# A change to a kernel

A Trainium2 kernel in Tile for eight cores. Each change is traced through the code before it is run; then its result is given, and at the end why.

## The inputs

From the reference program:

~~~python
D_MODEL = 2048
BATCH = 1
SEQ = 256
DEPTH = 1
HEAD_DIM = 64
N_Q_HEADS = 16
N_KV_HEADS = 4
Q_PER_KV = N_Q_HEADS // N_KV_HEADS
ATTN_WIDTH = N_Q_HEADS * HEAD_DIM
KV_WIDTH = N_KV_HEADS * HEAD_DIM
WINDOW = 128
BLOCK = 128
NUM_BUCKETS = 32
MAX_EXACT = NUM_BUCKETS // 2
MAX_DISTANCE = 128
CONV_CHANNELS = D_MODEL // 2
CONV_WIDTH = 31
D_FF = ((8 * D_MODEL + 3 * 256 - 1) // (3 * 256)) * 256
EPS = 1e-6
IN_SIZES = [ATTN_WIDTH, KV_WIDTH, KV_WIDTH, CONV_CHANNELS, CONV_CHANNELS, D_MODEL, D_MODEL]
IN_WIDTH = sum(IN_SIZES)
IN_SPLITS = [int(s) for s in np.cumsum(IN_SIZES)[:-1]]
N_MOD = 6
kernel_name = "hybrid_swa_sink_conformer_conv_gated_block"
_drawn_inputs = setup_float32
def setup_float32(seed: int = 0) -> dict:
    key = jax.random.key(0)
    ks = jax.random.split(key, 24)
    nrm = lambda k, shape, s: jax.random.normal(k, shape, jnp.float32) * s
    d = D_MODEL
    return {
        "x": nrm(ks[0], (BATCH, SEQ, d), 1.0),
        "c": nrm(ks[1], (BATCH, d), 1.0),
        "w_ada": nrm(ks[2], (DEPTH, d, N_MOD * d), 0.5 * d ** -0.5),
        "b_ada": nrm(ks[3], (DEPTH, N_MOD * d), 0.02),
        "norm_mix_g": 1.0 + nrm(ks[4], (DEPTH, d), 0.02),
        "w_in": nrm(ks[5], (DEPTH, d, IN_WIDTH), d ** -0.5),
        "q_norm_g": 1.0 + nrm(ks[6], (DEPTH, HEAD_DIM), 0.02),
        "k_norm_g": 1.0 + nrm(ks[7], (DEPTH, HEAD_DIM), 0.02),
        "attn_sinks": nrm(ks[8], (DEPTH, N_Q_HEADS), 0.5),
        "rel_bias": nrm(ks[9], (NUM_BUCKETS, N_Q_HEADS), 0.5),
        "w_attn_out": nrm(ks[10], (DEPTH, ATTN_WIDTH, d), ATTN_WIDTH ** -0.5),
        "conv_w": nrm(ks[11], (DEPTH, CONV_WIDTH, CONV_CHANNELS), CONV_WIDTH ** -0.5),
        "conv_b": nrm(ks[12], (DEPTH, CONV_CHANNELS), 0.02),
        "conv_ln_g": 1.0 + nrm(ks[13], (DEPTH, CONV_CHANNELS), 0.02),
        "conv_ln_b": nrm(ks[14], (DEPTH, CONV_CHANNELS), 0.02),
        "w_conv_out": nrm(ks[15], (DEPTH, CONV_CHANNELS, d), CONV_CHANNELS ** -0.5),
        "w_mix_out": nrm(ks[16], (DEPTH, d, d), d ** -0.5),
        "norm_ffn_g": 1.0 + nrm(ks[17], (DEPTH, d), 0.02),
        "w_ffn_in": nrm(ks[18], (DEPTH, d, 2 * D_FF), d ** -0.5),
        "w_ffn_out": nrm(ks[19], (DEPTH, D_FF, d), D_FF ** -0.5),
    }
def setup_float32(seed=0):
    import zlib
    import numpy as np
    out = dict(_drawn_inputs(seed))
    spreads = {}
    factors = {'b_ada': 2.994,
     'norm_mix_g': 8.0,
     'q_norm_g': 8.0,
     'k_norm_g': 8.0,
     'attn_sinks': 139.947,
     'rel_bias': 3.959,
     'conv_b': 8.0,
     'conv_ln_g': 29.52,
     'conv_ln_b': 30.882,
     'norm_ffn_g': 8.0}
    for name, (base, spread) in spreads.items():
        noise = np.random.default_rng([zlib.crc32(name.encode()), seed]).standard_normal(out[name].shape)
        drawn = base * np.exp(spread * noise) if base else spread * noise
        out[name] = __import__('jax').numpy.asarray(drawn.astype(out[name].dtype))
    for name, factor in factors.items():
        out[name] = (out[name] * factor).astype(out[name].dtype)
    return out
def setup_inputs():
    return {k: jnp.asarray(v).astype(jnp.bfloat16) for k, v in setup_float32(0).items()}
~~~

## The kernel

This version passes the check below. Lines that stand in the diff are not repeated here, as marked.

~~~python
import math
import numpy as np
import ml_dtypes
import concourse.bass as bass
import concourse.tile as tile
from concourse import mybir
F32 = mybir.dt.float32
BF = mybir.dt.bfloat16
ACT = mybir.ActivationFunctionType
ALU = mybir.AluOpType
AX = mybir.AxisListType
D = 2048
NCORE = 8
FF = 5632
FS = FF // NCORE
EPS = 1e-6
ALL8 = ("core_a", "core_b", "hbm")
NEG = -1e30
# ... lines 19 to 25 stand in the diff
        "rel_bias": last2,
        "conv_w": (None, None, ALL8),
        "conv_b": last2,
        "conv_ln_g": last2,
        "conv_ln_b": last2,
        "w_attn_out": (None, None, ALL8),
        "w_conv_out": (None, None, ALL8),
        "w_mix_out": (None, None, ALL8),
        "w_ffn_out": (None, None, ALL8),
    }
def _buckets():
    n = np.arange(128)
    nf = np.maximum(n, 1).astype(np.float32)
    large = 16 + (np.log(nf / np.float32(16)) / np.float32(math.log(128 / 16)) * np.float32(16)).astype(np.int32)
    large = np.minimum(large, 31)
    return np.where(n < 16, n, large)
def _constants():
    ident = np.eye(128, dtype=np.float32)
    anti = ident[::-1]
    hot = np.zeros((128, 384), np.float32)
    bk = _buckets()
    for j in range(384):
        dist = 255 - j
        if 0 <= dist < 128:
# ... lines 50 to 64 stand in the diff
        tc.sbuf_pool(name="ap", bufs=1) as ap,
        tc.sbuf_pool(name="tp", bufs=2) as tp,
        tc.psum_pool(name="pp", bufs=6) as pp,
        tc.psum_pool(name="ps", bufs=2) as ps,
    ):
        pid = sp.partition_id()
        inflight = []
        def stream(dst, src):
            ins_ = sp.dma_start(out=dst, in_=src)
            if len(inflight) >= 4:
                tc.add_manual_dep(
                    ins_.ins, inflight[-4].ins.name,
                    mybir.DependencyInfo(mybir.DependencyClass.Sync, mybir.DependencyReason.DATA),
                    reason="stream depth",
                )
# ... lines 80 to 112 stand in the diff
                stream(wada[s][:, 4 * k4:4 * k4 + 4, :],
                       kview(ada_src[:, bass.ds(pid * 256 + s * D, 256)], 512 * k4, 512))
# ... lines 115 to 124 stand in the diff
        for k4 in range(4):
# ... lines 126 to 131 stand in the diff
                for j, c0 in enumerate((1024, 1280)):
                    stream(wqkv[:, 4 * k4 - 4:4 * k4 + 4, 128 + 64 * j:192 + 64 * j],
                           kview(win[:, bass.ds((pid // 2) * 64 + c0, 64)], 512 * k4 - 512, 1024))
# ... lines 135 to 169 stand in the diff
        uall = ap.tile([128, 8, 256], BF, name="uall")
        asend = ap.tile([128, 256], BF, name="asend")
        aall = ap.tile([128, 8, 256], BF, name="aall")
        msend = [ap.tile([128, 256], BF, name=f"msend{h}") for h in range(2)]
        mall = [ap.tile([128, 8, 256], BF, name=f"mall{h}") for h in range(2)]
        x1send = ap.tile([128, 2, 257], BF, name="x1send")
        x1all = ap.tile([128, 8, 2, 257], BF, name="x1all")
# ... lines 177 to 183 stand in the diff
        xflat = x1all[:].rearrange("p r k f -> p (r k f)")
        oall = [xflat[:, 2048 * t:2048 * t + 2048].rearrange("p (r f) -> p r f", r=8) for t in range(2)]
        identb = cb[:, 0:128]
# ... lines 187 to 192 stand in the diff
        pool.memset(mhalf[:], -0.5)
        cmean = ap.tile([8, 2], F32, name="cmean")
        dve.memset(cmean[:, 0:1], 1.0 / 1024)
        dve.memset(cmean[:, 1:2], 1.0 / 2048)
        upad = ap.tile([128, 286], BF, name="upad")
        pool.memset(upad[:], 0.0)
        dve.memset(rb[32:33, :], 1.0)
        rinvb = ap.tile([128, 257], F32, name="rinvb")
# ... lines 201 to 236 stand in the diff
            dve.tensor_scalar(lnh[:], PT[:, 64:66], 0.5, None, op0=ALU.mult)
# ... lines 238 to 245 stand in the diff
            dve.tensor_copy(brow[:], pb[:])
            pool.dma_start(out=fscr[:, :], in_=brow[:])
            bias = ap.tile([128, 2, 256], BF, name="bias")
            for h in range(2):
# ... lines 250 to 367 stand in the diff
            lcol = ap.tile([128, 4], F32, name="lcol")
            dve.tensor_copy(lcol[:], pcol[:])
            lv = ap.tile([128, 4], F32, name="lv")
            dve.tensor_tensor(lv[:, 0:2], lcol[:, 0:2], lcol[:, 0:2], op=ALU.mult)
            dve.tensor_tensor(lv[:, 0:2], lcol[:, 2:4], lv[:, 0:2], op=ALU.subtract)
# ... lines 373 to 382 stand in the diff
            dve.tensor_tensor(z[:], vs[:, 0:256], pln[:, 0:256], op=ALU.mult)
            dve.tensor_tensor(z[:], z[:], pln[:, 256:512], op=ALU.add)
            dve.tensor_scalar(z[:], z[:], lnh[:, 0:1], lnh[:, 1:2], op0=ALU.mult, op1=ALU.add)
            tz = ap.tile([128, 256], F32, name="tz")
# ... lines 387 to 400 stand in the diff
            for hf in range(2):
                tok = slice(128 * hf, 128 * hf + 128)
                for kk in range(2):
                    fs = slice(128 * kk, 128 * kk + 128)
                    py = pp.tile([128, 256], F32, name="py", tag="acc")
                    for i, (w, src) in enumerate(((wao, aall), (wco, uall))):
                        for r in range(8):
                            pe.matmul(py[:, 128 * i:128 * i + 128], w[:, r, fs], src[:, r, tok], start=(r == 0), stop=(r == 7))
                    mt = tp.tile([128, 256], F32, name="mt")
                    for i in range(2):
                        dve.scalar_tensor_tensor(mt[:, 128 * i:128 * i + 128], tg[:, i, 256 * kk + 128 * hf:256 * kk + 128 * hf + 128],
                                                 1.0, py[:, 128 * i:128 * i + 128], op0=ALU.add, op1=ALU.mult)
# ... lines 413 to 419 stand in the diff
            for hf in range(2):
                tok = slice(128 * hf, 128 * hf + 128)
                so = 0 if hf == 0 else 129
                pr1 = ps.tile([1, 128], F32, name="pr1", tag="sm")
                for kk in range(2):
                    fs = slice(128 * kk, 128 * kk + 128)
                    pm = pp.tile([128, 128], F32, name="pmix", tag="acc")
                    for k in range(16):
                        pe.matmul(pm[:], wmix[:, k, fs], mall[hf][:, k // 2, 128 * (k % 2):128 * (k % 2) + 128],
                                  start=(k == 0), stop=(k == 15))
                    dve.scalar_tensor_tensor(x1[:, kk, tok], pm[:], gt2[:, kk:kk + 1], xT[:, kk, tok], op0=ALU.mult, op1=ALU.add)
                    act.activation(x1send[:, kk, so:so + 128], x1[:, kk, tok], ACT.Copy, scale=Af[:, kk:kk + 1])
                lo, hi = (0, 129) if hf == 0 else (129, 257)
                gather(x1all[:, :, :, lo:hi], x1send[:, :, lo:hi], "R p k f -> S p R k f")
                for kk in range(2):
                    sqx = tp.tile([128, 128], F32, name="sqx")
                    act.activation(sqx[:], x1[:, kk, tok], ACT.Square)
                    pe.matmul(pr1[:], onesf[:, 0:1], sqx[:], start=(kk == 0), stop=(kk == 1))
                dve.tensor_copy(r1row[hf][:], pr1[:])
                gather(r1all[hf][:], r1row[hf][:], "R p f -> S (R p) f")
            r1c = ap.tile([128, 4], F32, name="r1c")
            for hf in range(2):
                prc = ps.tile([128, 1], F32, name="prc", tag="sm")
                pe.matmul(prc[:], r1all[hf][:], cmean[:, 1:2], start=True, stop=True)
                dve.tensor_scalar(r1c[:, hf:hf + 1], prc[:], EPS, None, op0=ALU.add)
                rsqrt_pool(r1c[:, 2 + hf:3 + hf], r1c[:, hf:hf + 1], 1, "r1c")
                rdg = tp.tile([128, 128], F32, name="rdg")
                dve.tensor_scalar(rdg[:], identf, r1c[:, 2 + hf:3 + hf], None, op0=ALU.mult)
                prb_ = ps.tile([128, 128], F32, name="prb_", tag="sm")
                pe.matmul(prb_[:], onesf[:], rdg[:], start=True, stop=True)
# ... lines 450 to 477 stand in the diff
                dve.tensor_scalar(gdg[:, kk, :], identf, mods[:, 5, kk:kk + 1], None, op0=ALU.mult)
            pgt = ps.tile([128, 256], F32, name="pgt", tag="sm")
            pe.matmul(pgt[:], onesf[:], gdg[:].rearrange("p a b -> p (a b)"), start=True, stop=True)
            gtb = ap.tile([128, 256], F32, name="gtb")
            act.copy(gtb[:], pgt[:])
            x1n = ap.tile([128, 2, 256], F32, name="x1n")
            for t in range(2):
                px = ps.tile([128, 256], F32, name="px", tag="sm")
                for kk in range(2):
# ... lines 487 to 508 stand in the diff
~~~

## The check

Each version is built for the chip and then run in the instruction-level simulator with its race detector on. The run must end, and the outputs must be finite and agree with the reference within bounds. A version can fail by a data race, a semaphore race, a deadlock, NaN or inf, wrong values, a read of memory that it has not written, or a refusal by the build. The simulator fills memory that was never written with NaN and refuses most reads of bytes that still belong to an earlier tile. Tile gives a tile its slot at its first write; tiles of one tag take their slots in the order in which the code first writes them, while other ready work may be reordered; a deadlock over slots is found when the kernel is built. The race detector takes semaphore waits and drains, with what follows from them, as order. Queue order serves between TensorE's matmuls and transposes, except in the row-tile case below; on another engine it does not order a compute instruction's write after an earlier compute instruction's read, whatever the distance. It also counts as data races, when nothing orders them, two engines on one PSUM bank and 32-partition quadrant, reads included; two matmuls from different row tiles of one tiling mode into one bank and quadrant; and two Pool instructions in which different Q7 cores both read or both write the same 16 partitions, the cores being counted from each operand's start partition. A wait on an engine's compute instruction covers its earlier compute instructions. Most reads of SBUF or PSUM bytes last written under another tensor's name are refused, padding included.

## Change 1, to the kernel above

~~~diff
--- before.py
+++ after.py
@@ -19,7 +19,6 @@
 def input_shard_spec():
     last2 = (None, ALL8)
     return {
-        "x": (None, None, ALL8),
         "norm_mix_g": last2,
         "norm_ffn_g": last2,
         "attn_sinks": last2,
@@ -50,15 +49,14 @@
             hot[bk[dist], j] = 1.0
         else:
             hot[32, j] = NEG
-    return np.concatenate([ident, anti, hot], axis=1).astype(ml_dtypes.bfloat16), ident
+    return np.concatenate([ident, anti, hot], axis=1).astype(ml_dtypes.bfloat16)
 def kernel(tc, ins, outs):
     nc = tc.nc
     out = outs[0]
     pe, dve, act, pool, sp = nc.tensor, nc.vector, nc.scalar, nc.gpsimd, nc.sync
     groups = [list(range(NCORE))]
-    cbf, cf32 = _constants()
+    cbf = _constants()
     cbf_d = nc.inline_tensor(cbf, name="cbf")
-    cf32_d = nc.inline_tensor(cf32, name="cf32")
     fscr = nc.dram_tensor("fscr", [2, 384], BF)
     with (
         tc.sbuf_pool(name="wp", bufs=1) as wp,
@@ -80,33 +78,46 @@
             inflight.append(ins_)
         def kview(src, rows0, rows):
             return src[rows0:rows0 + rows, :].rearrange("(k p) c -> p k c", p=128)
-        xs = ap.tile([128, 2, 256], BF, name="xs")
-        sp.dma_start(out=xs[:], in_=ins["x"][0].rearrange("(t p) c -> p t c", p=128))
-        P = ap.tile([68, 128], BF, name="P")
-        act.dma_start(out=P[0:16, :], in_=ins["c"].rearrange("o (k p) -> (o k) p", p=128))
+        ada_off = {1: 0, 0: 8192, 2: 61440, 4: 69632, 3: 77824, 5: 69632}
+        xf = wp.tile([128, 2, 2048], BF, name="xf", offset=77824)
+        xnT = wp.tile([128, 16, 256], BF, name="xnT", offset=61440)
+        xsrc = ins["x"][0].rearrange("(t p) c -> t p c", p=128)
+        for t in range(2):
+            for q in range(2):
+                sp.dma_start(out=xf[:, t, 1024 * q:1024 * q + 1024], in_=xsrc[t, :, 1024 * q:1024 * q + 1024])
+        P1 = ap.tile([32, 128], BF, name="P1")
+        P2 = ap.tile([36, 128], BF, name="P2")
+        act.dma_start(out=P1[0:16, :], in_=ins["c"].rearrange("o (k p) -> (o k) p", p=128))
+        cb = ap.tile([128, 640], BF, name="cb")
+        act.dma_start(out=cb[:, 0:128], in_=cbf_d[:, 0:128])
+        act.dma_start(out=P1[28:30, :], in_=ins["norm_mix_g"].rearrange("o (k p) -> (o k) p", p=128))
+        act.dma_start(out=P1[30:32, :], in_=ins["norm_ffn_g"].rearrange("o (k p) -> (o k) p", p=128))
         sp.dma_start(
-            out=P[16:28, :].rearrange("(s h) p -> s h p", h=2) if False else P[16:28, :],
+            out=P1[16:28, :],
             in_=ins["b_ada"].rearrange("o (s d) -> (o s) d", s=6)[:, bass.ds(pid * 256, 256)].rearrange("s (h p) -> s h p", p=128),
         )
-        cb = ap.tile([128, 640], BF, name="cb")
-        act.dma_start(out=cb[:], in_=cbf_d[:, :])
-        cf = ap.tile([128, 128], F32, name="cf")
-        act.dma_start(out=cf[:], in_=cf32_d[:, :])
-        act.dma_start(out=P[28:30, :], in_=ins["norm_mix_g"].rearrange("o (k p) -> (o k) p", p=128))
-        act.dma_start(out=P[30:32, :], in_=ins["norm_ffn_g"].rearrange("o (k p) -> (o k) p", p=128))
-        act.dma_start(out=P[32:63, :], in_=ins["conv_w"][0])
-        act.dma_start(out=P[63:64, :], in_=ins["conv_b"][:, :])
-        act.dma_start(out=P[64:65, :], in_=ins["conv_ln_g"][:, :])
-        act.dma_start(out=P[65:66, :], in_=ins["conv_ln_b"][:, :])
+        st = ap.tile([128, 2, 2], F32, name="st")
+        for t in range(2):
+            ja = tp.tile([128, 1024], BF, name="junk")
+            act.activation(ja[:], xf[:, t, 0:1024], ACT.Square, accum_out=st[:, t, 0:1])
+            jd = tp.tile([128, 1024], BF, name="junk")
+            dve.scalar_tensor_tensor(jd[:], xf[:, t, 1024:2048], 1.0, xf[:, t, 1024:2048], op0=ALU.mult, op1=ALU.mult,
+                                     accum_out=st[:, t, 1:2])
+        act.dma_start(out=P2[0:31, :], in_=ins["conv_w"][0])
+        act.dma_start(out=P2[31:32, :], in_=ins["conv_b"][:, :])
+        act.dma_start(out=P2[32:33, :], in_=ins["conv_ln_g"][:, :])
+        act.dma_start(out=P2[33:34, :], in_=ins["conv_ln_b"][:, :])
         for h in range(2):
-            act.dma_start(out=P[66:67, 64 * h:64 * h + 64], in_=ins["q_norm_g"][:, :])
-            act.dma_start(out=P[67:68, 64 * h:64 * h + 64], in_=ins["k_norm_g"][:, :])
+            act.dma_start(out=P2[34:35, 64 * h:64 * h + 64], in_=ins["q_norm_g"][:, :])
+            act.dma_start(out=P2[35:36, 64 * h:64 * h + 64], in_=ins["k_norm_g"][:, :])
         rb = ap.tile([33, 2], BF, name="rb")
         act.dma_start(out=rb[0:32, :], in_=ins["rel_bias"][:, :], allow_slow_non_contiguous=True)
         snk = ap.tile([128, 2], BF, name="snk")
-        act.dma_start(out=snk[:], in_=ins["attn_sinks"].broadcast_to([128, 2]) if False else ins["attn_sinks"][0:1, :].to_broadcast([128, 2]))
-        ada_off = {1: 0, 0: 8192, 2: 63488, 4: 71680, 3: 79872, 5: 71680}
-        wada = {s: wp.tile([128, 16, 256], BF, name=f"wada{s}", offset=ada_off[s]) for s in (1, 0, 2, 4, 3)}
+        act.dma_start(out=snk[:], in_=ins["attn_sinks"][0:1, :].to_broadcast([128, 2]))
+        act.dma_start(out=cb[:, 128:640], in_=cbf_d[:, 128:640])
+        cf = ap.tile([128, 128], F32, name="cf")
+        xs = ap.tile([128, 2, 256], BF, name="xs")
+        wada = {s: wp.tile([128, 16, 256], BF, name=f"wada{s}", offset=ada_off[s]) for s in (1, 0)}
         ada_src = ins["w_ada"][0]
         def load_ada(s):
             for k4 in range(4):
@@ -115,10 +126,10 @@
         wcab = wp.tile([128, 16, 256], BF, name="wcab", offset=16384)
         wqkv = wp.tile([128, 16, 256], BF, name="wqkv", offset=24576)
         diag = wp.tile([128, 31, 128], BF, name="diag", offset=32768)
-        wg = [wp.tile([128, 16, 256], BF, name=f"wg{i}", offset=47104 + 8192 * i) for i in range(2)]
-        wco = wp.tile([128, 8, 256], BF, name="wco", offset=88064)
-        wao = wp.tile([128, 8, 256], BF, name="wao", offset=92160)
-        wmix = wp.tile([128, 16, 256], BF, name="wmix", offset=96256)
+        wg = [wp.tile([128, 16, 256], BF, name=f"wg{i}", offset=45056 + 8192 * i) for i in range(2)]
+        wco = wp.tile([128, 8, 256], BF, name="wco", offset=86016)
+        wao = wp.tile([128, 8, 256], BF, name="wao", offset=90112)
+        wmix = wp.tile([128, 16, 256], BF, name="wmix", offset=94208)
         win = ins["w_in"][0]
         load_ada(1)
         load_ada(0)
@@ -126,6 +137,7 @@
             for j, c0 in enumerate((1536, 2560)):
                 stream(wcab[:, 4 * k4:4 * k4 + 4, 128 * j:128 * j + 128],
                        kview(win[:, bass.ds(pid * 128 + c0, 128)], 512 * k4, 512))
+        sp.dma_start(out=xs[:], in_=ins["x"][0][:, bass.ds(pid * 256, 256)].rearrange("(t p) c -> p t c", p=128))
         for k4 in range(4):
             stream(wqkv[:, 4 * k4:4 * k4 + 4, 0:128], kview(win[:, bass.ds(pid * 128, 128)], 512 * k4, 512))
             if k4 % 2 == 1:
@@ -135,35 +147,41 @@
         for i, c0 in enumerate((3584, 5632)):
             for k4 in range(4):
                 stream(wg[i][:, 4 * k4:4 * k4 + 4, :], kview(win[:, bass.ds(pid * 256 + c0, 256)], 512 * k4, 512))
-        for w, nm in ((wco, "w_conv_out"), (wao, "w_attn_out")):
-            for k4 in range(2):
-                stream(w[:, 4 * k4:4 * k4 + 4, :], kview(ins[nm][0], 512 * k4, 512))
-        load_ada(2)
-        for k4 in range(4):
-            stream(wmix[:, 4 * k4:4 * k4 + 4, :], kview(ins["w_mix_out"][0], 512 * k4, 512))
-        load_ada(4)
-        load_ada(3)
+        def stream_mid():
+            for s in (2, 4, 3):
+                wada[s] = wp.tile([128, 16, 256], BF, name=f"wada{s}", offset=ada_off[s])
+            for w, nm in ((wco, "w_conv_out"), (wao, "w_attn_out")):
+                for k4 in range(2):
+                    stream(w[:, 4 * k4:4 * k4 + 4, :], kview(ins[nm][0], 512 * k4, 512))
+            load_ada(2)
+            for k4 in range(4):
+                stream(wmix[:, 4 * k4:4 * k4 + 4, :], kview(ins["w_mix_out"][0], 512 * k4, 512))
+            load_ada(4)
+            load_ada(3)
         def stream_ffn():
-            wfi_t = wp.tile([128, 16, 1472], BF, name="wfi", offset=0)
+            wfi_t = wp.tile([128, 16, 2, 704], BF, name="wfi", offset=0)
             wfi = ins["w_ffn_in"][0]
-            for k2 in range(8):
-                for i in range(2):
-                    stream(wfi_t[:, 2 * k2:2 * k2 + 2, 768 * i:768 * i + 704], kview(wfi[:, bass.ds(pid * FS + i * FF, FS)], 256 * k2, 256))
+            for c0, cn in ((0, 384), (384, 320)):
+                for k2 in range(8):
+                    for i in range(2):
+                        stream(wfi_t[:, 2 * k2:2 * k2 + 2, i, c0:c0 + cn],
+                               kview(wfi[:, bass.ds(pid * FS + (i * FF + c0), cn)], 256 * k2, 256))
             return wfi_t
         def stream_ffn_out():
             wada[5] = wp.tile([128, 16, 256], BF, name="wada5", offset=ada_off[5])
             load_ada(5)
-            wfo = wp.tile([128, 6, 8, 256], BF, name="wfo", offset=47104)
+            wfo = wp.tile([128, 6, 8, 256], BF, name="wfo", offset=45056)
             wfo_src = ins["w_ffn_out"][0].rearrange("(r f) c -> f r c", r=8)
-            for j in range(6):
-                n = 128 if j < 5 else 64
+            for j in range(5):
                 for r4 in range(2):
-                    stream(wfo[0:n, j, 4 * r4:4 * r4 + 4, :], wfo_src[128 * j:128 * j + n, 4 * r4:4 * r4 + 4, :])
+                    stream(wfo[:, j, 4 * r4:4 * r4 + 4, :], wfo_src[128 * j:128 * j + 128, 4 * r4:4 * r4 + 4, :])
+            last = wfo_src[640:704, :, :].rearrange("p (r e) c -> p r e c", e=2)
+            for e in range(2):
+                stream(wfo[64 * e:64 * e + 64, 5, 0:4, :], last[:, :, e, :])
             return wfo
-        c2 = ap.tile([128, 2], F32, name="c2")
-        c2all = ap.tile([128, 8, 2], F32, name="c2all")
-        hsend = ap.tile([128, 512], BF, name="hsend")
-        hall = ap.tile([128, 8, 512], BF, name="hall")
+        ab = ap.tile([128, 4], F32, name="ab")
+        aball = ap.tile([128, 8, 4], F32, name="aball")
+        h16 = ap.tile([128, 16, 256], BF, name="h16")
         srow = ap.tile([1, 512], F32, name="srow")
         sall = ap.tile([8, 512], F32, name="sall")
         usend = ap.tile([128, 256], BF, name="usend")
@@ -177,7 +195,7 @@
         r1row = [ap.tile([1, 128], F32, name=f"r1row{h}") for h in range(2)]
         r1all = [ap.tile([8, 128], F32, name=f"r1all{h}") for h in range(2)]
         gsend = [ap.tile([128, 256], BF, name=f"gsend{j}") for j in range(6)]
-        hflat = hall[:].rearrange("p r f -> p (r f)")
+        hflat = h16[:].rearrange("p r f -> p (r f)")
         gall = [hflat[:, 2048 * i:2048 * i + 2048].rearrange("p (r f) -> p r f", r=8) for i in range(2)]
         gall += [uall[:], aall[:], mall[0][:], mall[1][:]]
         osend = [ap.tile([128, 256], BF, name=f"osend{t}") for t in range(2)]
@@ -187,6 +205,7 @@
         antib = cb[:, 128:256]
         hotb = cb[0:33, 256:640]
         identf = cf[:, :]
+        dve.tensor_copy(cf[:], identb)
         onesf = ap.tile([128, 128], F32, name="onesf")
         dve.memset(onesf[:], 1.0)
         mhalf = ap.tile([128, 8], F32, name="mhalf")
@@ -201,36 +220,57 @@
         dve.memset(rinvb[:], 1.0)
         def rsqrt_pool(dst, src, n, nm):
             pool.tensor_tensor(dst, src, mhalf[:, 0:n], op=ALU.pow)
-        shared = [c2all[:], hall[:], sall[:], uall[:], aall[:], mall[0][:], mall[1][:], x1all[:],
+        shared = [aball[:], h16[:], sall[:], uall[:], aall[:], mall[0][:], mall[1][:], x1all[:],
                   r1all[0][:], r1all[1][:]]
-        with tc.collective(replica_groups=groups, shared_outs=shared, sems=19) as cc:
+        with tc.collective(replica_groups=groups, shared_outs=shared, sems=18) as cc:
             nsem = [0]
             def gather(o, i, pat):
                 s = cc.sems[nsem[0]]
                 nsem[0] += 1
                 inc = cc.remote_dma_broadcast_einops(o, i, remote_sem=s, repeat=pat)
                 cc.wait_inc(s, inc, acquire=[o])
-            junk = tp.tile([128, 256], F32, name="junk")
-            for t in range(2):
-                act.activation(junk[:], xs[:, t, :], ACT.Square, accum_out=c2[:, t:t + 1])
-            gather(c2all[:], c2[:], "R p f -> S p R f")
             ms = ap.tile([128, 2], F32, name="ms")
-            dve.tensor_reduce(ms[:], c2all[:].rearrange("p r t -> p t r"), axis=AX.X, op=ALU.add)
+            dve.tensor_tensor(ms[:], st[:, :, 0], st[:, :, 1], op=ALU.add)
             dve.tensor_scalar(ms[:], ms[:], 1.0 / D, EPS, op0=ALU.mult, op1=ALU.add)
             rin = ap.tile([128, 2], F32, name="rin")
             rsqrt_pool(rin[:], ms[:], 2, "rin")
-            xn = ap.tile([128, 2, 256], BF, name="xn")
             for t in range(2):
-                dve.tensor_scalar(xn[:, t, :], xs[:, t, :], rin[:, t:t + 1], None, op0=ALU.mult)
-            ptp = ps.tile([128, 68], BF, name="ptp", tag="sm")
-            pe.transpose(ptp[:], P[:], identb[0:68, 0:68])
+                dve.tensor_scalar(xf[:, t, :], xf[:, t, :], rin[:, t:t + 1], None, op0=ALU.mult)
+            ptp = ps.tile([128, 32], BF, name="ptp", tag="sm")
+            pe.transpose(ptp[:], P1[:], identb[0:32, 0:32])
             PT = ap.tile([128, 68], F32, name="PT")
-            dve.tensor_copy(PT[:], ptp[:])
+            dve.tensor_copy(PT[:, 0:32], ptp[:])
             th = ap.tile([128, 16], F32, name="th")
             act.activation(th[:], PT[:, 0:16], ACT.Tanh, scale=0.5)
             dve.scalar_tensor_tensor(th[:], th[:], 1.0, PT[:, 0:16], op0=ALU.add, op1=ALU.mult)
             cact = ap.tile([128, 16], BF, name="cact")
             dve.tensor_scalar(cact[:], th[:], 0.5, None, op0=ALU.mult)
+            for t in range(2):
+                for q in range(2):
+                    tq = pp.tile([128, 8, 128], BF, name="tq", tag="acc")
+                    for k in range(8):
+                        pe.transpose(tq[:, k, :], xf[:, t, 128 * (8 * q + k):128 * (8 * q + k) + 128], identb)
+                    (dve.tensor_copy if q == 0 else act.copy)(xnT[:, 8 * q:8 * q + 8, 128 * t:128 * t + 128], tq[:])
+            def modulation(s, nm):
+                pm = ps.tile([128, 2], F32, name=nm, tag="sm")
+                for hf in range(2):
+                    for k in range(16):
+                        pe.matmul(pm[:, hf:hf + 1], wada[s][:, k, 128 * hf:128 * hf + 128], cact[:, k:k + 1],
+                                  start=(k == 0), stop=(k == 15))
+                return pm
+            mods = ap.tile([128, 6, 2], F32, name="mods")
+            def add_bias(s, pm):
+                dve.tensor_tensor(mods[:, s, :], pm[:], PT[:, 16 + 2 * s:18 + 2 * s], op=ALU.add)
+            def scale_of(dst, s, g0):
+                dve.scalar_tensor_tensor(dst, mods[:, s, :], 1.0, PT[:, g0:g0 + 2], op0=ALU.add, op1=ALU.mult)
+            add_bias(1, modulation(1, "pm1"))
+            scale_of(ab[:, 0:2], 1, 28)
+            pm0 = modulation(0, "pm0")
+            dve.tensor_tensor(ab[:, 2:4], pm0[:], PT[:, 16:18], op=ALU.add)
+            gather(aball[:], ab[:], "R p f -> S p R f")
+            ptp2 = ps.tile([128, 36], BF, name="ptpb", tag="sm")
+            pe.transpose(ptp2[:], P2[:], identb[0:36, 0:36])
+            dve.tensor_copy(PT[:, 32:68], ptp2[:])
             convw = ap.tile([128, 31], F32, name="convw")
             dve.tensor_scalar(convw[:], PT[:, 32:63], 0.5, None, op0=ALU.mult)
             lnh = ap.tile([128, 2], F32, name="lnh")
@@ -238,8 +278,48 @@
             qg = ap.tile([128, 1], F32, name="qg")
             dve.tensor_scalar(qg[:], PT[:, 66:67], 0.125, None, op0=ALU.mult)
             kg = PT[:, 67:68]
+            for k in range(16):
+                sc_, sh_ = aball[:, k // 2, k % 2:k % 2 + 1], aball[:, k // 2, 2 + k % 2:3 + k % 2]
+                if k % 3 == 2:
+                    act.activation(h16[:, k, :], xnT[:, k, :], ACT.Identity, bias=sh_, scale=sc_)
+                else:
+                    dve.tensor_scalar(h16[:, k, :], xnT[:, k, :], sc_, sh_, op0=ALU.mult, op1=ALU.add)
+            def hT(k):
+                return h16[:, k, :]
+            dsplit = [0] * 15 + [1] * 8 + [2] * 8
             for j in range(31):
-                dve.tensor_scalar(diag[:, j, :], identb, convw[:, j:j + 1], None, op0=ALU.mult)
+                if dsplit[j] == 0:
+                    dve.tensor_scalar(diag[:, j, :], identb, convw[:, j:j + 1], None, op0=ALU.mult)
+                elif dsplit[j] == 1:
+                    act.activation(diag[:, j, :], identb, ACT.Copy, scale=convw[:, j:j + 1])
+                else:
+                    pool.tensor_scalar(diag[:, j, :], identb, convw[:, j:j + 1], None, op0=ALU.mult)
+            stream_mid()
+            pc = [pp.tile([128, 256], F32, name=f"pc{j}", tag="acc") for j in range(2)]
+            for k in range(16):
+                for j in range(2):
+                    pe.matmul(pc[j][:], wcab[:, k, 128 * j:128 * j + 128], hT(k), start=(k == 0), stop=(k == 15))
+            pq = [pp.tile([128, 256], F32, name=f"pq{t}", tag="acc") for t in range(2)]
+            def qkv(k0, k1):
+                for k in range(k0, k1):
+                    for t in range(2):
+                        pe.matmul(pq[t][:], hT(k)[:, 128 * t:128 * t + 128], wqkv[:, k, :], start=(k == 0), stop=(k == 15))
+            tb = tp.tile([128, 256], F32, name="tb")
+            act.activation(tb[:], pc[1][:], ACT.Tanh, scale=0.5)
+            dve.scalar_tensor_tensor(upad[:, 30:286], tb[:], 1.0, pc[0][:], op0=ALU.add, op1=ALU.mult)
+            qkv(0, 8)
+            pv = pp.tile([128, 256], F32, name="pv", tag="acc")
+            for j in range(31):
+                pe.matmul(pv[:], diag[:, j, :], upad[:, j:j + 256], start=(j == 0), stop=(j == 30))
+            vs = ap.tile([128, 512], F32, name="vs")
+            cbias = PT[:, 63:64]
+            act.activation(vs[:, 0:256], pv[:], ACT.Identity, bias=cbias)
+            act.activation(vs[:, 256:512], pv[:], ACT.Square, bias=cbias)
+            qkv(8, 16)
+            pst = ps.tile([1, 512], F32, name="pst", tag="sm")
+            pe.matmul(pst[:], onesf[:, 0:1], vs[:], start=True, stop=True)
+            dve.tensor_copy(srow[:], pst[:])
+            gather(sall[:], srow[:], "R p f -> S (R p) f")
             pb = ps.tile([2, 384], F32, name="pb", tag="sm")
             pe.matmul(pb[:], rb[:], hotb, start=True, stop=True)
             brow = ap.tile([2, 384], BF, name="brow")
@@ -250,118 +330,92 @@
                 v = fscr[h:h + 1, 0:1]
                 toe = bass.AP(tensor=v.tensor, offset=v.offset, ap=[[1, 128], [1, 256]])
                 pool.dma_start(out=bias[:, h, :], in_=toe)
-            def transposed_x(src, nm):
-                t_ = ps.tile([128, 2, 256], BF, name=nm, tag="sm")
-                for kk in range(2):
-                    for t in range(2):
-                        pe.transpose(t_[:, kk, 128 * t:128 * t + 128], src[:, t, 128 * kk:128 * kk + 128], identb)
-                return t_
-            xTp = transposed_x(xs, "xTp")
+            xTp = ps.tile([128, 2, 256], BF, name="xTp", tag="sm")
+            for kk in range(2):
+                for t in range(2):
+                    pe.transpose(xTp[:, kk, 128 * t:128 * t + 128], xs[:, t, 128 * kk:128 * kk + 128], identb)
             xT = ap.tile([128, 2, 256], F32, name="xT")
-            dve.tensor_copy(xT[:], xTp[:])
-            def modulation(s, nm):
-                pm = ps.tile([128, 2], F32, name=nm, tag="sm")
-                for hf in range(2):
-                    for k in range(16):
-                        pe.matmul(pm[:, hf:hf + 1], wada[s][:, k, 128 * hf:128 * hf + 128], cact[:, k:k + 1],
-                                  start=(k == 0), stop=(k == 15))
-                return pm
-            mods = ap.tile([128, 6, 2], F32, name="mods")
-            def add_bias(s, pm):
-                dve.tensor_tensor(mods[:, s, :], pm[:], PT[:, 16 + 2 * s:18 + 2 * s], op=ALU.add)
-            def scale_of(s, g0, nm):
-                A = ap.tile([128, 2], F32, name=nm)
-                dve.scalar_tensor_tensor(A[:], mods[:, s, :], 1.0, PT[:, g0:g0 + 2], op0=ALU.add, op1=ALU.mult)
-                return A
-            add_bias(1, modulation(1, "pm1"))
-            Am = scale_of(1, 28, "Am")
-            add_bias(0, modulation(0, "pm0"))
-            xnT = transposed_x(xn, "xnT")
-            for kk in range(2):
-                dve.tensor_scalar(hsend[:, 256 * kk:256 * kk + 256], xnT[:, kk, :], Am[:, kk:kk + 1],
-                                  mods[:, 0, kk:kk + 1], op0=ALU.mult, op1=ALU.add)
-            gather(hall[:], hsend[:], "R p f -> S p R f")
-            def hT(k):
-                return hall[:, k // 2, 256 * (k % 2):256 * (k % 2) + 256]
-            pc = pp.tile([128, 512], F32, name="pc", tag="acc")
-            for j in range(2):
-                for k in range(16):
-                    pe.matmul(pc[:, 256 * j:256 * j + 256], wcab[:, k, 128 * j:128 * j + 128], hT(k),
+            act.copy(xT[:], xTp[:])
+            tg = ap.tile([128, 2, 512], F32, name="tg")
+            pg = [pp.tile([128, 512], F32, name=f"pg{i}", tag="acc") for i in range(2)]
+            def gate(i, k0, k1):
+                for kk, k in [(q // 16, q % 16) for q in range(2 * k0, 2 * k1)]:
+                    pe.matmul(pg[i][:, 256 * kk:256 * kk + 256], wg[i][:, k, 128 * kk:128 * kk + 128], hT(k),
                               start=(k == 0), stop=(k == 15))
-            tb = tp.tile([128, 256], F32, name="tb")
-            act.activation(tb[:], pc[:, 256:512], ACT.Tanh, scale=0.5)
-            dve.scalar_tensor_tensor(upad[:, 30:286], tb[:], 1.0, pc[:, 0:256], op0=ALU.add, op1=ALU.mult)
-            pq = []
-            for t in range(2):
-                p_ = pp.tile([128, 256], F32, name=f"pq{t}", tag="acc")
-                for k in range(16):
-                    pe.matmul(p_[:], hT(k)[:, 128 * t:128 * t + 128], wqkv[:, k, :], start=(k == 0), stop=(k == 15))
-                pq.append(p_)
-            pv = pp.tile([128, 256], F32, name="pv", tag="acc")
-            for j in range(31):
-                pe.matmul(pv[:], diag[:, j, :], upad[:, j:j + 256], start=(j == 0), stop=(j == 30))
-            vs = ap.tile([128, 512], F32, name="vs")
-            cbias = PT[:, 63:64]
-            act.activation(vs[:, 0:256], pv[:], ACT.Identity, bias=cbias)
-            act.activation(vs[:, 256:512], pv[:], ACT.Square, bias=cbias)
-            pst = ps.tile([1, 512], F32, name="pst", tag="sm")
-            pe.matmul(pst[:], onesf[:, 0:1], vs[:], start=True, stop=True)
-            dve.tensor_copy(srow[:], pst[:])
-            gather(sall[:], srow[:], "R p f -> S (R p) f")
+                if k1 == 16:
+                    act.activation(tg[:, i, :], pg[i][:], ACT.Tanh, scale=0.5)
             vb = ap.tile([128, 2, 64], BF, name="vb")
             ssq = ap.tile([128, 2, 3], F32, name="ssq")
             for t in range(2):
                 sq = tp.tile([128, 192], F32, name="sq")
                 act.activation(sq[:], pq[t][:, 0:192], ACT.Square)
                 dve.tensor_reduce(ssq[:, t, :], sq[:].rearrange("p (g d) -> p g d", d=64), axis=AX.X, op=ALU.add)
-                dve.tensor_copy(vb[:, t, :], pq[t][:, 192:256])
             ssf = ssq[:].rearrange("p t g -> p (t g)")
             dve.tensor_scalar(ssf, ssf, 1.0 / 64, EPS, op0=ALU.mult, op1=ALU.add)
             rq = ap.tile([128, 2, 3], F32, name="rq")
             rsqrt_pool(rq[:].rearrange("p t g -> p (t g)"), ssf, 6, "rq")
-            qT = ap.tile([128, 256], BF, name="qT")
-            kT = ap.tile([128, 256], BF, name="kT")
             for t in range(2):
-                qk = tp.tile([128, 256], BF, name="qk")
-                for h in range(2):
-                    dve.tensor_scalar(qk[:, 64 * h:64 * h + 64], pq[t][:, 64 * h:64 * h + 64], rq[:, t, h:h + 1], None, op0=ALU.mult)
-                for h in range(2):
-                    dve.tensor_scalar(qk[:, 128 + 64 * h:192 + 64 * h], pq[t][:, 128:192], rq[:, t, 2:3], None, op0=ALU.mult)
-                pt = ps.tile([128, 256], BF, name="pqk", tag="sm")
-                for i in range(2):
-                    pe.transpose(pt[:, 128 * i:128 * i + 128], qk[:, 128 * i:128 * i + 128], identb)
-                dve.tensor_scalar(qT[:, 128 * t:128 * t + 128], pt[:, 0:128], qg[:], None, op0=ALU.mult)
-                dve.tensor_scalar(kT[:, 128 * t:128 * t + 128], pt[:, 128:256], kg, None, op0=ALU.mult)
+                act.copy(vb[:, t, :], pq[t][:, 192:256])
             snf = ap.tile([128, 2], F32, name="snf")
             dve.tensor_copy(snf[:], snk[:])
-            pa = pp.tile([128, 256], F32, name="pa", tag="acc")
+            nsnf = ap.tile([128, 2], F32, name="nsnf")
+            dve.tensor_scalar(nsnf[:], snk[:], -1.0, None, op0=ALU.mult)
+            qk = []
+            for t in range(2):
+                q_ = tp.tile([128, 256], F32, name="qk")
+                dve.tensor_tensor(q_[:, 0:128].rearrange("p (h d) -> p h d", d=64), pq[t][:, 0:128].rearrange("p (h d) -> p h d", d=64),
+                                  rq[:, t, 0:2].rearrange("p (h o) -> p h o", o=1).to_broadcast([128, 2, 64]), op=ALU.mult)
+                for h in range(2):
+                    dve.tensor_scalar(q_[:, 128 + 64 * h:192 + 64 * h], pq[t][:, 128:192], rq[:, t, 2:3], None, op0=ALU.mult)
+                qk.append(q_)
+            gate(0, 0, 16)
+            qkT = []
+            for i, gn_ in ((1, kg), (0, qg[:])):
+                pt = ps.tile([128, 256], F32, name="pqk", tag="sm")
+                for t in range(2):
+                    pe.transpose(pt[:, 128 * t:128 * t + 128], qk[t][:, 128 * (i):128 * i + 128], identf)
+                d_ = ap.tile([128, 256], F32, name=f"qkT{i}")
+                dve.tensor_scalar(d_[:], pt[:], gn_, None, op0=ALU.mult)
+                qkT.append(d_)
+            kT, qT = qkT
+            gate(1, 0, 4)
+            sc = []
             for b in range(2):
                 nk = 128 * (b + 1)
-                for h in range(2):
-                    sc = pp.tile([128, 256], F32, name="sc", tag="acc")
-                    pe.matmul(sc[:, 0:nk], qT[64 * h:64 * h + 64, 128 * b:128 * b + 128], kT[64 * h:64 * h + 64, 0:nk],
+                s_ = [pp.tile([128, 256], F32, name=f"sc{b}{h}", tag="acc") for h in range(2)]
+                for h in range(2):
+                    pe.matmul(s_[h][:, 0:nk], qT[64 * h:64 * h + 64, 128 * b:128 * b + 128], kT[64 * h:64 * h + 64, 0:nk],
                               start=True, stop=False)
-                    pe.matmul(sc[:, 0:nk], antib, bias[:, h, 256 - nk:256], start=False, stop=True)
-                    mx = tp.tile([128, 4], F32, name="mx")
-                    dve.tensor_reduce(mx[:, 0:1], sc[:, 0:nk], axis=AX.X, op=ALU.max)
-                    dve.tensor_scalar(mx[:, 1:2], mx[:, 0:1], snf[:, h:h + 1], -1.0, op0=ALU.max, op1=ALU.mult)
-                    pr = tp.tile([128, 256], F32, name="pr")
-                    act.activation(pr[:, 0:nk], sc[:, 0:nk], ACT.Exp, bias=mx[:, 1:2], accum_out=mx[:, 2:3])
-                    act.activation(mx[:, 3:4], snf[:, h:h + 1], ACT.Exp, bias=mx[:, 1:2])
-                    dve.tensor_tensor(mx[:, 2:3], mx[:, 2:3], mx[:, 3:4], op=ALU.add)
-                    dve.reciprocal(mx[:, 3:4], mx[:, 2:3])
-                    prb = tp.tile([128, 256], BF, name="prb")
-                    dve.tensor_scalar(prb[:, 0:nk], pr[:, 0:nk], mx[:, 3:4], None, op0=ALU.mult)
-                    ptp2 = ps.tile([128, 256], BF, name="ptp2", tag="sm")
-                    for i in range(b + 1):
-                        pe.transpose(ptp2[:, 128 * i:128 * i + 128], prb[:, 128 * i:128 * i + 128], identb)
-                    prT = tp.tile([128, 256], BF, name="prT")
-                    dve.tensor_copy(prT[:, 0:nk], ptp2[:, 0:nk])
-                    for i in range(b + 1):
-                        pe.matmul(pa[64 * h:64 * h + 64, 128 * b:128 * b + 128], vb[:, i, :], prT[:, 128 * i:128 * i + 128],
-                                  start=(i == 0), stop=(i == b))
-            dve.tensor_copy(asend[:], pa[:])
-            gather(aall[:], asend[:], "R p f -> S p R f")
+                for h in range(2):
+                    pe.matmul(s_[h][:, 0:nk], antib, bias[:, h, 256 - nk:256], start=False, stop=True)
+                sc.append(s_)
+            gate(1, 4, 8)
+            mx = ap.tile([128, 5, 4], F32, name="mx")
+            for b in range(2):
+                nk = 128 * (b + 1)
+                u2 = slice(2 * b, 2 * b + 2)
+                for h in range(2):
+                    dve.tensor_reduce(mx[:, 0, 2 * b + h:2 * b + h + 1], sc[b][h][:, 0:nk], axis=AX.X, op=ALU.max)
+                dve.scalar_tensor_tensor(mx[:, 1, u2], mx[:, 0, u2], -1.0, nsnf[:], op0=ALU.mult, op1=ALU.min)
+                dve.tensor_tensor(mx[:, 2, u2], mx[:, 1, u2], snf[:], op=ALU.add)
+            pr = {}
+            for b in range(2):
+                nk = 128 * (b + 1)
+                for h in range(2):
+                    pr[b, h] = tp.tile([128, 256], F32, name="pr", bufs=4)
+                    act.activation(pr[b, h][:, 0:nk], sc[b][h][:, 0:nk], ACT.Exp, bias=mx[:, 1, 2 * b + h:2 * b + h + 1],
+                                   accum_out=mx[:, 3, 2 * b + h:2 * b + h + 1])
+                if b == 0:
+                    act.activation(mx[:, 4, :], mx[:, 2, :], ACT.Exp)
+            prb = {}
+            for b in range(2):
+                nk = 128 * (b + 1)
+                u2 = slice(2 * b, 2 * b + 2)
+                dve.tensor_tensor(mx[:, 3, u2], mx[:, 3, u2], mx[:, 4, u2], op=ALU.add)
+                dve.reciprocal(mx[:, 0, u2], mx[:, 3, u2])
+                for h in range(2):
+                    prb[b, h] = tp.tile([128, 256], BF, name="prb", bufs=4)
+                    dve.tensor_scalar(prb[b, h][:, 0:nk], pr[b, h][:, 0:nk], mx[:, 0, 2 * b + h:2 * b + h + 1], None, op0=ALU.mult)
             pcol = ps.tile([128, 4], F32, name="pcol", tag="sm")
             for i in range(4):
                 pe.matmul(pcol[:, i:i + 1], sall[:, 128 * i:128 * i + 128], cmean[:, 0:1], start=True, stop=True)
@@ -373,10 +427,28 @@
             dve.tensor_scalar(lv[:, 0:2], lv[:, 0:2], 0.0, EPS, op0=ALU.max, op1=ALU.add)
             lr = ap.tile([128, 4], F32, name="lr")
             rsqrt_pool(lr[:, 0:2], lv[:, 0:2], 2, "lr")
+            gate(1, 8, 12)
+            prT = {}
+            for b in range(2):
+                ptp2 = ps.tile([128, 2, 256], BF, name="ptp2", tag="sm")
+                for h in range(2):
+                    for i in range(b + 1):
+                        pe.transpose(ptp2[:, h, 128 * i:128 * i + 128], prb[b, h][:, 128 * i:128 * i + 128], identb)
+                prT[b] = tp.tile([128, 2, 256], BF, name="prT")
+                dve.tensor_copy(prT[b][:, :, 0:128 * (b + 1)], ptp2[:, :, 0:128 * (b + 1)])
             dve.scalar_tensor_tensor(lr[:, 2:4], lcol[:, 0:2], -1.0, lr[:, 0:2], op0=ALU.mult, op1=ALU.mult)
             ldg = ap.tile([128, 4, 128], F32, name="ldg")
             for i in range(4):
                 dve.tensor_scalar(ldg[:, i, :], identf, lr[:, i:i + 1], None, op0=ALU.mult)
+            gate(1, 12, 16)
+            pa = pp.tile([128, 256], F32, name="pa", tag="acc")
+            for b in range(2):
+                for i in range(b + 1):
+                    for h in range(2):
+                        pe.matmul(pa[64 * h:64 * h + 64, 128 * b:128 * b + 128], vb[:, i, :], prT[b][:, h, 128 * i:128 * i + 128],
+                                  start=(i == 0), stop=(i == b))
+            act.copy(asend[:], pa[:])
+            gather(aall[:], asend[:], "R p f -> S p R f")
             pln = ps.tile([128, 512], F32, name="pln", tag="sm")
             pe.matmul(pln[:], onesf[:], ldg[:].rearrange("p a b -> p (a b)"), start=True, stop=True)
             z = ap.tile([128, 256], F32, name="z")
@@ -387,14 +459,6 @@
             act.activation(tz[:], z[:], ACT.Tanh)
             dve.scalar_tensor_tensor(usend[:], tz[:], 1.0, z[:], op0=ALU.add, op1=ALU.mult)
             gather(uall[:], usend[:], "R p f -> S p R f")
-            tg = ap.tile([128, 2, 512], F32, name="tg")
-            for i in range(2):
-                pg = pp.tile([128, 512], F32, name="pg", tag="acc")
-                for kk in range(2):
-                    for k in range(16):
-                        pe.matmul(pg[:, 256 * kk:256 * kk + 256], wg[i][:, k, 128 * kk:128 * kk + 128], hT(k),
-                                  start=(k == 0), stop=(k == 15))
-                act.activation(tg[:, i, :], pg[:], ACT.Tanh, scale=0.5)
             add_bias(2, modulation(2, "pm2"))
             gt2 = ap.tile([128, 2], F32, name="gt2")
             dve.tensor_scalar(gt2[:], mods[:, 2, :], 0.5, None, op0=ALU.mult)
@@ -413,7 +477,8 @@
                     dve.tensor_tensor(msend[hf][:, fs], mt[:, 0:128], mt[:, 128:256], op=ALU.add)
                 gather(mall[hf][:], msend[hf][:], "R p f -> S p R f")
             add_bias(4, modulation(4, "pm4"))
-            Af = scale_of(4, 30, "Af")
+            Af = ap.tile([128, 2], F32, name="Af")
+            scale_of(Af[:], 4, 30)
             add_bias(3, modulation(3, "pm3"))
             dve.tensor_copy(x1send[:, :, 128:129], mods[:, 3, :].rearrange("p (k o) -> p k o", o=1))
             x1 = ap.tile([128, 2, 256], F32, name="x1")
@@ -450,28 +515,47 @@
                 dve.tensor_copy(rinvb[:, 129 * hf:129 * hf + 128], prb_[:])
             wfi_t = stream_ffn()
             wfo = stream_ffn_out()
-            def ffn_mm(wsel):
-                p_ = pp.tile([128, 257], F32, name="pf", tag="acc")
-                for k in range(16):
-                    pe.matmul(p_[:], wsel(k), x1all[:, k // 2, k % 2, :], start=(k == 0), stop=(k == 15))
+            def scaled(p_):
                 n_ = tp.tile([128, 258], F32, name="fn", bufs=4)
                 dve.tensor_tensor(n_[:, 0:257], p_[:], rinvb[:], op=ALU.mult)
                 return n_
-            for j in range(6):
-                if j < 5:
-                    gn = ffn_mm(lambda k: wfi_t[:, k, 128 * j:128 * j + 128])
-                    un = ffn_mm(lambda k: wfi_t[:, k, 768 + 128 * j:896 + 128 * j])
-                    n, u0 = 128, 0
-                else:
-                    dve.tensor_copy(wfi_t[:, :, 704:768], wfi_t[:, :, 1408:1472])
-                    gn = un = ffn_mm(lambda k: wfi_t[:, k, 640:768])
-                    n, u0 = 64, 64
+            def tok2(t_, p0, n):
+                return t_[p0:p0 + n, :].rearrange("p (h t) -> p h t", t=129)[:, :, 0:128]
+            def activate(j, gn, un, n, u0):
                 sg = tp.tile([128, 258], F32, name="sg")
                 act.activation(sg[0:n, 0:257], gn[0:n, 0:257], ACT.Silu, bias=gn[0:n, 128:129])
-                tok2 = lambda t_, p0: t_[p0:p0 + n, :].rearrange("p (h t) -> p h t", t=129)[:, :, 0:128]
-                dve.scalar_tensor_tensor(gsend[j][0:n, :].rearrange("p (h t) -> p h t", t=128), tok2(un, u0), un[u0:u0 + n, 128:129],
-                                         tok2(sg, 0), op0=ALU.add, op1=ALU.mult)
-                gather(gall[j][0:n], gsend[j][0:n, :], "R p f -> S p R f")
+                for o0 in ((0,) if n == 128 else (0, 64)):
+                    dve.scalar_tensor_tensor(gsend[j][o0:o0 + n, :].rearrange("p (h t) -> p h t", t=128), tok2(un, u0, n),
+                                             un[u0:u0 + n, 128:129], tok2(sg, 0, n), op0=ALU.add, op1=ALU.mult)
+                gather(gall[j], gsend[j][:], "R p f -> S p R f")
+            def ffn_group(js):
+                acc = {}
+                for j in js:
+                    for i in range(2 if j < 5 else 1):
+                        acc[j, i] = pp.tile([128, 257], F32, name="pf", tag="acc")
+                def mm(j, i, k):
+                    rhs = x1all[:, k // 2, k % 2, :]
+                    if j < 5:
+                        pe.matmul(acc[j, i][:], wfi_t[:, k, i, 128 * j:128 * j + 128], rhs, start=(k == 0), stop=(k == 15))
+                    else:
+                        for q in range(2):
+                            pe.matmul(acc[j, 0][64 * q:64 * q + 64, :], wfi_t[:, k, q, 640:704], rhs, start=(k == 0), stop=(k == 15))
+                for k in range(12):
+                    for j, i in acc:
+                        mm(j, i, k)
+                for j in js:
+                    for i in range(2 if j < 5 else 1):
+                        for k in range(12, 16):
+                            mm(j, i, k)
+                    if j < 5:
+                        gn = scaled(acc[j, 0])
+                        un = scaled(acc[j, 1])
+                        activate(j, gn, un, 128, 0)
+                    else:
+                        gn = scaled(acc[j, 0])
+                        activate(j, gn, gn, 64, 64)
+            ffn_group((0, 1, 2))
+            ffn_group((3, 4, 5))
             add_bias(5, modulation(5, "pm5"))
             gdg = ap.tile([128, 2, 128], F32, name="gdg")
             for kk in range(2):
@@ -487,22 +571,23 @@
                     pe.transpose(px[:, 128 * kk:128 * kk + 128], x1[:, kk, 128 * t:128 * t + 128], identf)
                 act.copy(x1n[:, t, :], px[:])
             po = [pp.tile([128, 256], F32, name=f"po{t}", tag="acc") for t in range(2)]
-            def fo(t, js):
-                for j in js:
-                    n = 128 if j < 5 else 64
-                    for r in range(8):
-                        pe.matmul(po[t][:], gall[j][0:n, r, 128 * t:128 * t + 128], wfo[0:n, j, r, :],
-                                  start=(j == 0 and r == 0), stop=(j == 5 and r == 7))
+            for j in range(5):
+                for r in range(8):
+                    for t in range(2):
+                        pe.matmul(po[t][:], gall[j][:, r, 128 * t:128 * t + 128], wfo[:, j, r, :],
+                                  start=(j == 0 and r == 0), stop=False)
+            for i in range(4):
+                for t0 in range(2):
+                    for e in range(2):
+                        t = t0 ^ e
+                        pe.matmul(po[t][:], gall[5][64 * e:64 * e + 64, 2 * i + e, 128 * t:128 * t + 128],
+                                  wfo[64 * e:64 * e + 64, 5, i, :], start=False, stop=(i == 3 and t0 == 1))
             def fin(t):
                 fe = tp.tile([128, 256], F32, name="fe")
                 dve.tensor_tensor(fe[:], po[t][:], gtb[:], op=ALU.mult)
                 dve.tensor_tensor(osend[t][:], fe[:], x1n[:, t, :], op=ALU.add)
                 gather(oall[t], osend[t][:], "R p f -> S p R f")
-            fo(0, range(0, 3))
-            fo(1, range(0, 3))
-            fo(0, range(3, 6))
             fin(0)
-            fo(1, range(3, 6))
             fin(1)
         for t in range(2):
             sp.dma_start(out=out[0, 128 * t:128 * t + 128, :], in_=oall[t].rearrange("p r f -> p (r f)"))
~~~

### Trace

1. Hunks in order.
- Spec: `"x"` is no longer sharded. `_constants` returns one bf16 array, so `cf32_d` goes.
- Loads: full `xf` (offset 77824) and `xnT` (61440) appear. `P` splits into `P1`/`P2`, `cb` loads in two pieces, and `st` takes the square sums. `junk` changes size.
- `wp` offsets shift by 2048. The `xs` load moves, and `stream_mid` delays wco, wao, wada2, wmix, wada4 and wada3.
- `wfi` becomes `[128,16,2,704]`. `wfo` piece 5 is packed on two partition halves.
- Buffers: `ab`, `aball` and `h16` replace `c2`, `c2all`, `hsend` and `hall`; `sems` goes from 19 to 18.
- Norm, transposes, modulation and `h16` are computed locally. `diag` is split over three engines. `pc`, `pq` and the gates are interleaved.
- Attention is restructured: F32 `qk`, four `sc` tiles, `mx` `[128,5,4]`.
- FFN is grouped, with column tiles for j=5. Output matmuls use 64-row halves for piece 5.

2. `wp` layout in bytes: wada1 0–8192, wada0 8192–16384, wcab to 24576, wqkv to 32768, diag 32768–40704, wg 45056–61440, xnT/wada2 61440–69632, wada4/wada5 69632–77824, xf/wada3 77824–86016, wco to 90112, wao to 94208, wmix to 102400. wfi is 16·2·704·2 = 45056, so it ends where wfo starts; wfo is 24576 and ends at 69632. Is xnT overwritten by wada2 while it is still needed? Its last reader is the `h16` loop, which is written before `stream_mid()` creates wada2. xf is last read by the `tq` transposes, also before. Later tiles at those offsets follow in program order, so Tile sees the dependencies. This closes.

3. Are all packed rows written? P1 gets 0:16, 16:28, 28:30 and 30:32. P2 gets 0:31, 31, 32, 33, and 34 and 35 in two halves each. `ptp` fills PT 0:32 and `ptpb` fills PT 32:68, so conv_w sits at 32–62, conv_b at 63, ln at 64–65, q/k gains at 66–67, as the readers index them. `cf` is written by `dve.tensor_copy(cf[:], identb)`, after the load of `cb[:, 0:128]`. `hotb` and `antib` come from the second `cb` load. Closed.

4. The norm. `st[:, t, 0]` and `st[:, t, 1]` are the two half sums of squares, added into `ms`, with 1/D and EPS following. Each core holds all of x, so no gather is needed. `tq` is 8·128·2 = 2048 bytes, one bank. Transposes there have even runs and unit step. For k=0, q=0 the source is columns 0:128; for q=1, k=7 it is 1920:2048, landing in `xnT[:, 15, …]`. `aball[:, k//2, k%2]` is the scale for feature block 2r+kk, and column 2+k%2 is the shift. Correct.

5. Semaphores: gathers are aball, sall, aall, uall, mall×2, x1all×2, r1all×2, g×6, o×2 = 18. This equals `sems=18`.

6. Could a peer's write into `gall[0]` (inside `h16`) hit pending local reads? The peer needs every core's `r1all` piece before its `rinvb` is ready. That piece comes after `msend`, which needs `tg`, the end of all gate reads; the `pc` and `qkv` reads feed the u and a gathers, needed earlier still. Ordered by data.

7. Slots, tag acc, 6 buffers. After four `tq`: pc0, pc1, pq0, pq1, pv, pg0, pg1, sc×4, pa. When sc is written, pg0, pg1 and four sc are live, which is six. pq was released after `vb`, `sq` and `qk`, none of which wait on sc. pg0 frees after its Tanh, and sc frees after Exp, before `pa`. `ffn_group((0,1,2))` holds 6, and each j's consumers come after that j's matmuls; the second group holds 5. `fn` has 4 buffers with two used per j. `pr` and `prb` have 4 each for four tiles. No cycle is visible.

8. Gates: `range(2*k0, 2*k1)` with kk = q//16. For i=1 the calls give q 0–7, 8–15, 16–23, 24–31. kk=1 starts at q=16, after the kk=0 group is done, so its `first_mm` clear is harmless. `pa`: for b=1 the order is i=0 h=0, i=0 h=1, i=1 h=0, i=1 h=1; h=0 and h=1 are different quadrants of one bank, and the Trainium skill's PSUM page states that such groups are independent. The j=5 FFN matmuls likewise use partitions 0:64 and 64:128 of one bank with full 128-row operands: column tiles, not row tiles.

9. Score matmuls: `qT[64*h:…]` uses row tile h but writes `s_[h]`, its own bank. The following `antib` matmul has 128 rows, so it is not another row tile of the same mode. Closed for the rule on one tiling mode.

10. Softmax: `mx1 = min(-max, -sink)`, `mx2 = mx1 + sink`, `exp(mx2)` is the sink term, and `accum_out` goes into row 3. All columns of row 2 are written before `act.activation(mx[:, 4, :], mx[:, 2, :], ACT.Exp)`. Correct.

11. j=5 activation: `acc[5,0]` has gate rows in 0:64 and up rows in 64:128. The result is written to `gsend[5]` rows 0:64 and 64:128, a duplicate, so gathering all of `gall[5]` reads written bytes. `wfo[64e:64e+64, 5, i]` holds r = 2i+e, matching `gall[5][64e…, 2i+e, …]`. Slots 4:8 of piece 5 are unwritten and unread. The sums are right.

12. The last matmuls: `t = t0 ^ e`, with operands at `64 * e`. By hand for i=0:
- t0=0, e=0: rows 0–63 into po[0].
- t0=0, e=1: rows 64–127 into po[1].
- t0=1, e=0: rows 0–63 into po[1].
- t0=1, e=1: rows 64–127 into po[0].
At i=1 rows 0–63 go into po[0] again; i=3 repeats the pattern and ends with the stops.
Question: do two row tiles meet in one bank without order? The second and third matmuls are neighbours, from row tile 64 and row tile 0, both K=64 and M=128 (one tiling mode), and both write all quadrants of po[1]'s bank. The alternation keeps only each e pair apart; it does not separate one t0 from the next. po[0] has the same meeting between the fourth matmul and the first of i=1.

13. Does something order them? No instruction of another engine stands between them and no semaphore is visible. Between two TensorE writes Tile leaves queue order. The Trainium skill's PSUM page says that different row tiles may not access one bank at the same time, that software must synchronise them, and that two such writes into one bank and quadrant raise a collision or give silently wrong sums. The tensor-engine page's in-order completion of matmuls does not keep their accesses from overlapping. The check excludes queue order across row tiles. The suspicion therefore stands.

14. Remaining: `fin(0)` and `fin(1)` read po after the stops, through Tile's waits. `pool.tensor_scalar` on diag uses SBUF operands only and writes separate j slices over the same partitions per core. No other fault is found.

15. Weighing: build, slots, semaphores and values all close. The row-tile meeting in po[1], and then po[0], happens on every schedule because program order on TensorE fixes no order that counts. The forecast is a data race on the PSUM bank of `po`.

Verdict before the run: it fails with a data race (chance of passing: 7 in 100).

### Result

The version failed with a data race.

~~~text
concourse.bass_interp.WorkerRaceCondition: Worker process crashed during simulation: 2 (exit code 1), 3 (exit code 1), 4 (exit code 1), 5 (exit code 1), 7 (exit code 1)
Worker 2 raised bass_rust.PsumBankConflict: PSUM bank conflict (core 1): PE WRITE(po1_1439) and the earlier PE WRITE(po1_1439) both use PSUM bank 0, partitions 0-31, and nothing orders them: the earlier instruction is PE instruction #1643 and engine PE is only synchronized with PE instructions through #1507. PSUM collision: two Tensor Engine matmuls from different row tiles (stationary operands at SBUF partitions 64 and 0, tiling mode 64x128) write the same PSUM bank quadrant (partitions 0-127 and 0-127) without ordering. The PE array runs different row tiles of one tiling mode concurrently; o [cut]
Prior Instruction I-1521 :  PE Matmult wait:S[DMAHW0_88]>=256 out=[dt.float32@po1_1439_set:[[256, 128], [1, 256]]] in=[dt.bfloat16@wfo_1119_set+796672:[[12288, 64], [1, 256]], dt.bfloat16@mall1_204_set+131456:[[2048, 64], [1, 128]]] start_tensor_calc=False stop_tensor_calc=False tile_size=(64, 128) tile_position=(64, 0) ldweights=False  layer=timed_kernel
Current Instruction I-1522 :  PE Matmult out=[dt.float32@po1_1439_set:[[256, 128], [1, 256]]] in=[dt.bfloat16@wfo_1119_set+10240:[[12288, 64], [1, 256]], dt.bfloat16@mall1_204_set+128:[[2048, 64], [1, 128]]] start_tensor_calc=False stop_tensor_calc=False tile_size=(64, 128) tile_position=(0, 0) ldweights=False  layer=timed_kernel
Prior Instruction Traceback:
File "kernel.py", line 583, in kernel
pe.matmul(po[t][:], gall[5][64 * e:64 * e + 64, 2 * i + e, 128 * t:128 * t + 128],
Current Instruction Traceback:
File "kernel.py
~~~

## Trying a fix

Step 12 found this fault. The message gives its first meeting: I-1521, from row tile 64, and I-1522, from row tile 0, both write `po1_1439` in PSUM bank 0 in mode 64x128. Each row tile needs its own accumulator bank, with the halves added afterwards.

~~~diff
--- before.py
+++ after.py
@@ -572,4 +572,5 @@
                 act.copy(x1n[:, t, :], px[:])
             po = [pp.tile([128, 256], F32, name=f"po{t}", tag="acc") for t in range(2)]
+            ph = [pp.tile([128, 256], F32, name=f"ph{t}", tag="acc") for t in range(2)]
             for j in range(5):
                 for r in range(8):
@@ -581,9 +582,11 @@
                     for e in range(2):
                         t = t0 ^ e
-                        pe.matmul(po[t][:], gall[5][64 * e:64 * e + 64, 2 * i + e, 128 * t:128 * t + 128],
-                                  wfo[64 * e:64 * e + 64, 5, i, :], start=False, stop=(i == 3 and t0 == 1))
+                        pe.matmul((po, ph)[e][t][:], gall[5][64 * e:64 * e + 64, 2 * i + e, 128 * t:128 * t + 128],
+                                  wfo[64 * e:64 * e + 64, 5, i, :], start=(e == 1 and i == 0), stop=(i == 3))
             def fin(t):
                 fe = tp.tile([128, 256], F32, name="fe")
-                dve.tensor_tensor(fe[:], po[t][:], gtb[:], op=ALU.mult)
+                dve.tensor_copy(fe[:], ph[t][:])
+                dve.tensor_tensor(fe[:], fe[:], po[t][:], op=ALU.add)
+                dve.tensor_tensor(fe[:], fe[:], gtb[:], op=ALU.mult)
                 dve.tensor_tensor(osend[t][:], fe[:], x1n[:, t, :], op=ALU.add)
                 gather(oall[t], osend[t][:], "R p f -> S p R f")
~~~

Row tile 0 now writes only `po`, and row tile 64 only `ph`, whose groups open at `i == 0`. Four `acc` tiles are live against six slots, after every `pf` tile has been read, so no slot cycle arises. The sum passes through `fe`, with one PSUM input per instruction and no new SBUF space. The remaining risk is a fault in the final gathers or the values that the stop at I-1522 hid; the trace gives no reason to expect one. Chance of passing: 88 in 100.

The patched version passed the check.

The pass confirms that this program runs without the reported collision and agrees with the reference; the patched version was not run on a chip. The patch cures the fault: `po` receives only row tile 0 of the 64-row mode and `ph` only row tile 64, so no order was added. Separate banks are one cure and not the only one: a wait between the two row tiles' writes to one bank would also meet the rule. The patch uses two more of the six `acc` slots, without enlarging the pool, and two more VectorE instructions per `fin`. The other printed split, the score matmuls, already gives each row tile its own `s_[h]`.

## Why change 1 failed

The check decides the case: queue order between TensorE instructions does not serve across row tiles, and two row tiles of one tiling mode in one bank and quadrant are a data race. Before the change piece 5 used `gall[j][0:n]` with n = 64, so it stayed in row tile 0. The hazard is real on a chip: error 1004 was measured from four fp32 columns per matmul, and these write 256. This kernel on a chip: not run.

The trace in hindsight. The forecast was right: step 12 found the reported pair and step 13 supplied the rule. One false detail: step 7 says "`fn` has 4 buffers with two used per j", but j=5 calls `scaled` once, so the second group uses five tiles, not six; the conclusion on slots is unaffected. The matching meeting on `po[0]` follows from the code but is not the printed pair. The patched version passed, which settles the slot, semaphore and value checks for the lines it keeps.

To carry over. When a short contraction is split over two row halves of the array, list the (row tile, PSUM bank) pair of every matmul, across every loop boundary and not only within the inner pair: two row tiles of one tiling mode must not meet unordered in one bank and quadrant.
